# A change to a kernel

A Trainium2 kernel in raw Bass. Each change is traced through the code before it is run; then its result is given, and at the end why.

## The inputs

From the reference program:

~~~python
D_MODEL = 2048
BATCH = 1
SEQ = 256
DEPTH = 1
CHUNK = 64
N_META = 16
Q_BLOCK = 128
EPS = 1e-6
D_SSM = D_MODEL // 2
SSM_GROUP = 16
N_SSM_GROUPS = D_SSM // SSM_GROUP
SSM_STATE = 64
DT_MIN = 1e-3
DT_MAX = 1e-1
MLA_HEADS = 8
QK_NOPE = 128
QK_ROPE = 64
V_HEAD = 128
Q_LORA = 512
KV_LORA = 256
D_ATTN = MLA_HEADS * V_HEAD
ROPE_BASE = 10000.0
D_MIX = D_SSM + D_ATTN
D_IN = D_SSM + Q_LORA + KV_LORA + QK_ROPE
D_FF = 5504
CONV_W = 3
_first_inputs = first_inputs
_narrow_inputs = first_inputs
DEPTH_2 = 2
HEAD_DIM = 128
N_MIXERS = 4
HEADS_PER_MIXER = D_MODEL // HEAD_DIM // N_MIXERS
GROUP_WIDTH = HEADS_PER_MIXER * HEAD_DIM
MIX_WIDTH = N_MIXERS * GROUP_WIDTH
ROPE_THETA = 500000.0
ROPE_FRACTION = 4
NSA_KV_WIDTH = HEAD_DIM
NSA_CMP_BLOCK = 32
NSA_CMP_STRIDE = 16
NSA_CMP_HIDDEN = 256
NSA_SLC_BLOCK = 64
NSA_TOPK = 16
NSA_LOCAL_BLOCKS = 2
NSA_WINDOW = 512
DIFF_QK_DIM = HEAD_DIM // 2
D_FF_2 = 5632
CONV_WIDTH = 3
NEG_INF = -1e30
FORCE_SCORE = 1e9
def setup_inputs(seed=0):
    out = dict(first_inputs(seed))
    for name, value in second_inputs(seed + 1).items():
        if name != "x":
            out[name + "_2"] = value
    return out
def setup_inputs(seed=0):
    import zlib
    import numpy as np
    out = dict(_drawn_inputs(seed))
    spreads = {}
    factors = {'lam_re': 3.229,
     'norm_mix_pre_2': 8.0,
     'norm_mix_post_2': 8.0,
     'norm_mlp_pre_2': 8.0,
     'norm_mlp_post_2': 8.0,
     'nsa_pe_k_2': 8.0,
     'nsa_pe_v_2': 8.0,
     'nsa_cmp_k1_2': 8.0,
     'nsa_cmp_k2_2': 8.0,
     'nsa_cmp_v1_2': 8.0,
     'nsa_cmp_v2_2': 7.11,
     'fox_forget_bias_2': 8.0,
     'diff_lambda_2': 8.0,
     'diff_norm_2': 64.0,
     'mlp_conv_b_2': 28.234}
    for name, (base, spread) in spreads.items():
        noise = np.random.default_rng([zlib.crc32(name.encode()), seed]).standard_normal(out[name].shape)
        drawn = base * np.exp(spread * noise) if base else spread * noise
        out[name] = jnp.asarray(drawn.astype(out[name].dtype))
    for name, factor in factors.items():
        out[name] = (out[name] * factor).astype(out[name].dtype)
    return out
~~~

## The kernel

This version passes the check below. Parts that the changes do not touch are left out, as marked.

~~~python
import math
from contextlib import ExitStack
import concourse.bass as bass
import numpy as np
from concourse import mybir
F32 = mybir.dt.float32
F32R = mybir.dt.float32r
ALU = mybir.AluOpType
ACT = mybir.ActivationFunctionType
P = 128
D = 2048
DC = D // P
TILE = 2048
RAW = 4
EPS = 1e-6
NEG = -1e30
META, SEQ = 16, 256
# ... lines 18 to 37 left out
T2 = SEQ
# ... lines 39 to 42 left out
SCALE_DIFF = 64 ** -0.5
# ... lines 44 to 49 left out
N1 = sum(TILES1.values()) + 2 * sum(PASSES1) + DC * len(PASSES1)
# ... lines 51 to 56 left out
        at = [slots + h for h in range(halves)]
# ... lines 58 to 97 left out
    at = 0
# ... lines 99 to 109 left out
    for name, count, each in (("in", 15, 1), ("sums", 1, 1), ("q_b", 1, 4), ("sums", 1, 1), ("q_b", 2, 4), ("k_b", 1, 8), ("rstd_t", 1, 1),
                              ("rope", 1, 5), ("v_b", 1, 6)):
# ... lines 112 to 117 left out
TK = T1 - META + 2
def back_plan():
    plan, uses, banks = [], {}, 0
    for kind, count, each in (("glu", TILES1["glu"], 0), ("w_out", TILES1["w_out"], 2)):
# ... lines 122 to 125 left out
    at = 0
# ... lines 127 to 134 left out
PLAN1, USE1, USES1 = back_plan()
PLAN2, USE2, USES2 = mixer_plan()
N2 = len(PLAN2)
NM2 = PLAN2.index(("up", 0, TILE, [], None))
FIRST2 = (0, NM2)
# ... lines 140 to 152 left out
V2 = {}
# ... lines 154 to 157 left out
    V2[_name] = _at
# ... lines 159 to 187 left out
        self.issued = 0
        self.serial = 0
        self.stopped = False
    def at(self, name, shape, offset, dtype=F32):
        self.serial += 1
        return self.nc.alloc_sbuf_tensor_at(f"{name}_{self.serial}", shape, dtype, offset=self.base + offset)
R_RAW = 0
R_WHI = R_RAW + RAW * TILE * 4
R_X = R_WHI + RAW * TILE * 4
CH = T1 * 4
R_XN = R_X + 16 * CH
R_F = R_XN + 32 * CH
# ... lines 200 to 202 left out
R_V = R_C + (R_C_SIZE + 31) // 32 * 32
R_S = R_V + (max(NV1, NV2) * 4 + 31) // 32 * 32
R_END = 212864
def build(nc, ins, outs, dbg=None, upto=None):
    ctx = ExitStack()
    with ctx:
        b = Builder(nc, ctx)
        assert R_S + 24000 < R_END, (R_S, R_END)
        sem = lambda n: ctx.enter_context(nc.semaphore(n))
        w_loaded = [sem(f"w_loaded{s}") for s in range(RAW)]
        w_hi = sem("w_hi")
        w_lo = sem("w_lo")
        w_used = sem("w_used")
        bank_free = sem("bank_free")
        stream_sems = [*w_loaded, w_hi, w_lo, w_used, bank_free]
        raw = b.at("raw", [P, RAW, TILE], R_RAW)
        wboth = b.at("w_split", [P, 2, RAW, TILE], R_RAW, F32R)
        wlo, whi = wboth[:, 0, :, :], wboth[:, 1, :, :]
        eps = b.at("eps", [P, 1], R_END - 64)
        unused = b.at("unused", [P, 1], R_END - 32)
        G = [ctx.enter_context(nc.psum_tensor(f"gemm{s}", [P, 512], F32)) for s in range(RAW)]
        A = [ctx.enter_context(nc.psum_tensor(f"att{s}", [P, 512], F32)) for s in range(4)]
# ... lines 225 to 233 left out
            def sem(self, name):
                s = nc.alloc_semaphore(f"{self.name}_{name}")
                self.sems.append(s)
                return s
# ... lines 238 to 248 left out
        xT = b.at("xT", [P, DC, T1], R_X)
# ... lines 250 to 256 left out
        def cst(name, n):
            at = cur["map"][name]
            return c0[:, at:at + n] if at < HEAD else cur["c"][:, at - HEAD:at - HEAD + n]
        NB = TILES1["w_in"] + TILES1["q_b"] + TILES1["kv_b"]
        UB = USES0
# ... lines 262 to 291 left out
        rstd_t = b.at("rstd_kv_tok", [P, 4], R_V + NV1 * 4 + 24)
# ... lines 293 to 347 left out
        tail = slice(META, T1)
# ... lines 349 to 771 left out
                def hi(n):
                    act.wait_ge(w_loaded[slot(n)], 16 * (n // RAW + 1))
                    if n >= RAW:
                        act.wait_ge(w_used, n - (RAW - 1))
                    wide = TILE if n < NB else PLAN1[n - NB][2]
                    act.copy(whi[:, slot(n), 0:wide], raw[:, slot(n), 0:wide]).then_inc(w_hi, 1)
                def root(std, bank_, dim):
                    act.activation(std, bank_[:, 0:T1], ACT.Sqrt, bias=eps[:, 0:1], scale=1.0 / dim).then_inc(rooted, 1)
# ... lines 780 to 946 left out
                def lo(n):
                    wide = TILE if n < NB else PLAN1[n - NB][2]
                    dve.wait_ge(w_hi, n + 1)
                    dve.tensor_tensor(wlo[:, slot(n), 0:wide], raw[:, slot(n), 0:wide], whi[:, slot(n), 0:wide].bitcast(F32),
                                      ALU.subtract).then_inc(w_lo, 1)
# ... lines 952 to 1068 left out
                def low(dst, src, gain_, high):
                    return dve.scalar_tensor_tensor(out=dst, in0=src, scalar=gain_, in1=high.bitcast(F32), op0=ALU.mult, op1=ALU.subtract)
# ... lines 1071 to 1076 left out
                def invert(std, k):
                    dve.wait_ge(rooted, k)
                    return dve.reciprocal(std, std).then_inc(inverted, 1)
# ... lines 1080 to 1142 left out
                dve.tensor_copy(rstd_t[:, 0:3], bank(USE0["rstd_t", 0])[:, 0:3]).then_inc(bank_free, 1)
# ... lines 1144 to 1237 left out
        v2 = b.at("vec2", [P, NV2], R_V)
        R_XT, R_FT = R_XN + 2 * DC * T2 * 4, R_F + 2 * DC * T2 * 4
        by_token = b.at("by_token", [P, 4], R_XT + 992)
        root_t, nought = by_token[:, 0:2], by_token[:, 2:4]
        c2 = b.at("const2", [P, NC2 - HEAD], R_C + 4 * HEAD)
        xp1 = b.at("x_pair1", [P, 2, DC, TK], R_XN, F32R)
        fp1 = b.at("f_pair1", [P, 2, DC, T2], R_F, F32R)
        sq1 = b.at("sq1", [P, 4, TK], R_S + 4 * CH)
# ... lines 1246 to 1252 left out
        ac1 = b.at("acted1", [P, 2, T2], R_S + 21 * CH)
        hid1 = b.at("hidden1", [P, 2, T2], R_S + 23 * CH)
# ... lines 1255 to 1260 stand in the diff
        pass_of1 = lambda j: max(p for p in range(len(PASSES1)) if up_at1[p] <= j)
        last = len(PASSES1) - 1
# ... lines 1263 to 1273 stand in the diff
            gain = lambda name, c: v1[:, V1[name] + c:V1[name] + c + 1]
# ... lines 1275 to 1290 stand in the diff
            def _(pool):
                pool.wait_ge(x_squared, 1)
                for c in range(1, DC):
                    pool.wait_ge(x_squared, c + 1)
# ... lines 1295 to 1303 stand in the diff
                    pe.matmul(out, whi[:, slot(n), at:at + P], hi_, start=start, stop=False)
                    pe.matmul(out, whi[:, slot(n), at:at + P], lo_, start=False, stop=False)
                    return pe.matmul(out, wlo[:, slot(n), at:at + P], hi_, start=False, stop=stop)
# ... lines 1307 to 1312 left out
                def out_step(t, k):
# ... lines 1314 to 1323 stand in the diff
                for t in range(2):
                    pe.wait_ge(w_lo, NB + 5 + t)
                    pe.wait_ge(bank_free, UB + USE1["w_out", t] - 2)
# ... lines 1327 to 1347 left out
                for n in range(NB + 20, N1):
# ... lines 1349 to 1388 left out
                    elif c >= 2:
                        pe.wait_ge(w_hi, n + 1)
                        pe.wait_ge(bank_free, UB + use - 3)
                        for j in range(np_):
                            pair_high(use, n, j, fp1, every)
                        pe.wait_ge(w_lo, n + 1)
# ... lines 1395 to 1414 stand in the diff
                    act.wait_ge(w_loaded[slot(n)], 16 * (n // RAW + 1))
                    act.wait_ge(w_used, n - (RAW - 1))
                    act.copy(whi[:, slot(n), 0:wide_of(n)], raw[:, slot(n), 0:wide_of(n)]).then_inc(w_hi, 1)
                def root(std, bank_, after, count, dim, little=eps):
                    act.wait_ge(after, count)
                    act.activation(std, bank_[:, 0:TK], ACT.Sqrt, bias=little[:, 0:1], scale=1.0 / dim).then_inc(rooted, 1)
# ... lines 1421 to 1448 left out
                for n in range(NB + 20, N1):
# ... lines 1450 to 1455 left out
                    if kind == "up":
# ... lines 1457 to 1466 left out
                        else:
# ... lines 1468 to 1470 left out
                            act.activation(cg1[:, j % 2, :], ug[:, j % 2, TK - T2:TK], ACT.Identity, bias=gain("conv_b", j),
                                           scale=gain("conv2", j)).then_inc(ident, 1)
                    elif k // DC == last:
# ... lines 1474 to 1483 stand in the diff
                    dve.wait_ge(w_hi, n + 1)
                    dve.tensor_tensor(wlo[:, slot(n), 0:wide_of(n)], raw[:, slot(n), 0:wide_of(n)],
                                      whi[:, slot(n), 0:wide_of(n)].bitcast(F32), ALU.subtract).then_inc(w_lo, 1)
                def low(dst, src, gain_, high):
                    return dve.scalar_tensor_tensor(out=dst, in0=src, scalar=gain_, in1=high.bitcast(F32), op0=ALU.mult, op1=ALU.subtract)
# ... lines 1489 to 1491 left out
                def invert(std, count):
                    dve.wait_ge(rooted, count)
                    dve.reciprocal(std, std).then_inc(inverted, 1)
                def low_f(j):
# ... lines 1496 to 1501 stand in the diff
                    dve.wait_ge(w_used, NB + 5 + c)
                    dve.tensor_tensor(a, bank(use)[:, 0:TK], rstd_a[:, :], ALU.mult).then_inc(bank_free, 1)
                    dve.tensor_tensor(s, bank(use + 1)[:, 0:TK], rstd_s[:, :], ALU.mult).then_inc(bank_free, 1)
                    dve.wait_ge(bank_free, UB + use + 2)
# ... lines 1506 to 1531 left out
                for n in range(NB + 20, N1):
# ... lines 1533 to 1569 left out
                        continue
# ... lines 1571 to 1595 stand in the diff
        xp2 = b.at("x_pair2", [P, 2, DC, T2], R_XN, F32R)
        fp2 = b.at("f_pair2", [P, 2, DC, T2], R_F, F32R)
        xh2, xl2, fh2, fl2 = xp2[:, 0, :, :], xp2[:, 1, :, :], fp2[:, 0, :, :], fp2[:, 1, :, :]
        R_FL = R_F + DC * T2 * 4
        R_D = R_S
# ... lines 1601 to 1635 left out
        st = b.at("stats2", [P, 4, 4], R_XT)
        gates = b.at("gates", [P, 2, 12], R_XT + 64)
        flog = b.at("log_forget", [P, 4, 8], R_XT + 192)
        lamb = b.at("lambda", [P, 16], R_XT + 320)
        rstd_t = b.at("rstd_token", [P, 2], R_XT + 960)
        rstd_x = b.at("rstd_x", [P, T2], R_XT + 1024)
        sq_sum = b.at("squares", [P, T2], R_FT + 1024)
        sq = b.at("sq2", [P, 4, T2], R_S)
        sq_x = b.at("sq_x", [P, 8, T2], R_S + 8192)
        scaled_y = b.at("y_scaled", [P, 4, T2], R_S + 4096)
# ... lines 1646 to 1694 left out
        def layer(l):
# ... lines 1696 to 1716 left out
            with Phase(f"layer{l}") as ph:
# ... lines 1718 to 1733 left out
                gain = lambda name, c: v2[:, V2[name] + c:V2[name] + c + 1]
# ... lines 1735 to 1740 stand in the diff
                    for n in range(max(0, b.issued - n0), min(N2 + RAW, n_all - n0)):
                        if n == NM2 + 2 * F2 + 2 * DC + RAW:
                            sp.wait_ge(conv, 4 * F2)
                            sp.dma_start(v2[:, :], ins["vec2"][l + 1]).then_inc(v_loaded, 16)
                        wide = wide_of(n)
                        sp.wait_ge(w_used, n0 + n - (RAW - 1))
                        sp.dma_start(raw[:, slot(n), 0:wide], stream[n0 + n][:, 0:wide]).then_inc(w_loaded[slot(n)], 16)
                    b.issued = min(n0 + N2 + RAW, n_all)
                    sp.wait_ge(v_loaded, 16)
                @ph.block.gpsimd
# ... lines 1751 to 1759 stand in the diff
                    pool.memset(hidh[:, :, :].bitcast(F32), 0.0)
# ... lines 1761 to 1778 left out
                def _(pe):
                    def keep_warm(count, pairs):
                        both = A[3][:, :].rearrange("p (a t) -> p a t", a=2)
                        for _ in range(count):
                            pe.matmul(both, pairs[:, 0, 0, 0:P], pairs[:, :, 0, :], start=True, stop=True, skip_group_check=True)
                    def sum_y(e):
# ... lines 1785 to 1789 left out
                        for i in (DC - 2, DC - 1):
                            if i == DC - 1:
                                keep_warm(3, fp2)
                            pe.wait_ge(y_squared, DC * e + i + 1)
                            for h in range(2):
                                m = pe.matmul(A[0][:, h:h + 1], sq[:, i % 4, h * P:h * P + P], cst("ones", 1), start=False,
# ... lines 1796 to 1802 stand in the diff
                        pe.matmul(both, whi[:, slot(n), k * P:k * P + P], pairs[:, :, k, :], start=(k == 0), stop=False, skip_group_check=True)
                    def pair_low(use, n, k, nk, pairs):
                        return pe.matmul(bank(use)[:, 0:T2], wlo[:, slot(n), k * P:k * P + P], pairs[:, 0, k, :], start=False,
                                         stop=(k == nk - 1), skip_group_check=True)
# ... lines 1807 to 1819 stand in the diff
                            pe.wait_ge(bank_free, u0 + use + i - 3)
# ... lines 1821 to 1827 stand in the diff
                                    pe.matmul(out, whi[:, slot(n + i), at], xh2[:, c, :], start=(c == 0), stop=False)
                                    pe.matmul(out, whi[:, slot(n + i), at], xl2[:, c, :], start=False, stop=False)
                                    m = pe.matmul(out, wlo[:, slot(n + i), at], xh2[:, c, :], start=False, stop=(c == DC - 1))
                                else:
                                    pair_high(use + i, n + i, c, xp2)
                                    m = pair_low(use + i, n + i, c, DC, xp2)
                                if c == DC - 1:
                                    m.then_inc(w_used, 1)
                            if c:
                                sum_x(c - 1, e)
                        sum_x(DC - 1, e)
                    def turn_rstd():
# ... lines 1840 to 1842 left out
                        m.then_inc(r_turned, 1)
# ... lines 1844 to 1850 stand in the diff
                        if u == first_of[0]:
                            pe.wait_ge(bank_free, u0 + USE2["cmp2", 0] + 1)
# ... lines 1853 to 1878 left out
                    def stick(q):
# ... lines 1880 to 1896 left out
                        if 2 <= q < 6:
# ... lines 1898 to 1903 left out
                            pe.matmul(A[3][:, 128:256], v4b[:, 1, h * P:(h + 1) * P], zmask[:, h % 2, 256:STICK], start=False, stop=True,
                                      skip_group_check=True).then_inc(z_value, 1)
                    def side(z):
                        if z is None:
# ... lines 1908 to 1914 stand in the diff
                            scores(s)
# ... lines 1916 to 1928 left out
                    def turn_hidden(a, use):
                        pe.wait_ge(hidden, a + 1)
                        pe.wait_ge(bank_free, u0 + use - 3)
                        for hc in range(2):
                            for part in range(2):
                                m = pe.matmul(bank(use)[:, hc * CMPW:(hc + 1) * CMPW], hidq[:, 256 * part + hc * P:256 * part + (hc + 1) * P],
# ... lines 1935 to 1941 stand in the diff
                        high_first = (kind, k) == ("a", 2)
                        pe.wait_ge(w_hi if kind in ("up", "dn") or high_first else w_lo, n0 + n + 1)
# ... lines 1944 to 1984 left out
                        elif kind == "cmp":
# ... lines 1986 to 1992 stand in the diff
# ... lines 1993 to 2042 left out
                        elif kind == "dn":
# ... lines 2044 to 2067 left out
                                m.then_inc(w_used, 1)
# ... lines 2069 to 2075 stand in the diff
                    def hi(n):
                        if n0 + n >= n_all:
                            return
                        wide = wide_of(n)
                        act.wait_ge(w_loaded[slot(n)], 16 * ((n0 + n) // RAW + 1))
                        act.wait_ge(w_used, n0 + n - (RAW - 1))
                        act.copy(whi[:, slot(n), 0:wide], raw[:, slot(n), 0:wide]).then_inc(w_hi, 1)
# ... lines 2083 to 2165 left out
                    def root(std, sums, after, count):
                        act.wait_ge(after, count)
                        act.activation(std, sums, ACT.Sqrt, bias=eps[:, 0:1], scale=1.0 / D).then_inc(rooted, 1)
# ... lines 2169 to 2173 left out
                    def join(e):
                        if e == 0:
                            act.activation(root_t, A[0][:, 0:2], ACT.Sqrt, bias=eps[:, 0:1], scale=1.0 / D).then_inc(rooted, 1)
                        else:
                            root(root_t, A[0][:, 0:2], y_summed, 2)
                        hi(FIRST2[e] + 2)
                        pre = ("mix_pre", "mlp_pre")[e]
# ... lines 2181 to 2192 stand in the diff
                            act.wait_ge(conv, 2 * k)
# ... lines 2194 to 2208 left out
                    def high_f(j):
# ... lines 2210 to 2216 stand in the diff
                                hi(n + 4)
# ... lines 2218 to 2252 left out
                def _(dve):
                    def lo(n):
                        if n0 + n >= n_all:
                            return
                        wide = wide_of(n)
                        dve.wait_ge(w_hi, n0 + n + 1)
                        dve.tensor_tensor(wlo[:, slot(n), 0:wide], raw[:, slot(n), 0:wide],
                                          whi[:, slot(n), 0:wide].bitcast(F32), ALU.subtract).then_inc(w_lo, 1)
# ... lines 2261 to 2277 left out
                            dve.tensor_tensor(sel[:, :], cst("ident", CMPW)[0:2 * CMPW], cst("ident", 2 * CMPW)[0:2 * CMPW, CMPW:2 * CMPW], ALU.add)
# ... lines 2279 to 2414 left out
                            stick(q)
# ... lines 2416 to 2422 stand in the diff
                        at = slice(h * TILE // parts, (h + 1) * TILE // parts)
                        dve.wait_ge(w_hi, n0 + n + 1)
                        return dve.tensor_tensor(wlo[:, slot(n), at], raw[:, slot(n), at], whi[:, slot(n), at].bitcast(F32), ALU.subtract)
                    def invert(std, count):
# ... lines 2427 to 2443 stand in the diff
                            if c == 1:
                                low_x(0, e)
                            if c >= 3:
                                low_x(c - 2, e)
                        low_x(DC - 2, e)
# ... lines 2449 to 2455 stand in the diff
                        dve.tensor_tensor(fl2[:, at, :], hid[:, j % 2, :], fh2[:, at, :].bitcast(F32), ALU.subtract).then_inc(f_low, 1)
                    def up(n, k):
# ... lines 2458 to 2464 left out
                        dve.wait_ge(u_copied, k + 1)
# ... lines 2466 to 2472 stand in the diff
                        if k == 2:
# ... lines 2474 to 2488 left out
                    def gather(c, e):
                        if c >= 3:
                            dve.wait_ge(gathered, (DC - 3) * e + c - 2)
                        dve.wait_ge(y_squared, DC * e + c)
                        dve.tensor_tensor(sq_sum[:, :], sq_sum[:, :], sq[:, (c - 1) % 4, :], ALU.add).then_inc(gathered, 1)
# ... lines 2494 to 2507 left out
                    def evac(n, kind, k):
                        use = USE2[kind, k]
# ... lines 2510 to 2516 stand in the diff
                            elif k < 6:
# ... lines 2518 to 2521 left out
                        elif kind in ("b", "c", "d"):
# ... lines 2523 to 2527 left out
                            else:
# ... lines 2529 to 2535 stand in the diff
                            if kind == "bv":
# ... lines 2537 to 2548 left out
                    def split_hidden(a):
# ... lines 2550 to 2553 left out
                        dve.tensor_tensor(hidl[:, 2 * a:2 * a + 2, 0:CMPW], turned_, hidh[:, 2 * a:2 * a + 2, 0:CMPW].bitcast(F32),
                                          ALU.subtract).then_inc(hidden_lo, 1)
# ... lines 2556 to 2562 stand in the diff
                            continue
                        late = kind == "dn" and k >= len(PASSES2) * DC - 2
                        if n not in FIRST2 and n - 1 not in FIRST2 and not late and kind != "w2":
# ... lines 2566 to 2571 stand in the diff
                                lo(n + 2)
# ... lines 2573 to 2579 stand in the diff
                            side(z)
# ... lines 2581 to 2655 left out
def _cols(w, first, count, width=P, nk=DC):
# ... lines 2657 to 2690 left out
        tiles["at"] = [_pack(token, [j * P for j in range(k, min(k + 7, DC))], slice(0, TOKW)) for k in range(0, DC, 7)]
        values = lambda at: [_pack(w, [(4 * k + j) * P for j in range(4)], slice(at + 1024, at + 1536)) for k in range(4)]
        for kind, at in (("d", 4368), ("c", 2828), ("b", 1292)):
# ... lines 2694 to 2738 left out
    last = np.zeros_like(vec2[0])
# ... lines 2740 to 2762 left out
    eye, ones = np.eye(P, dtype=f), np.ones((P, P), f)
# ... lines 2764 to 2813 left out
~~~

## The check

Each version is built for the chip and then run in the instruction-level simulator with its race detector on. The run must end, and the outputs must be finite and agree with the reference within bounds. A version can fail by a data race, a semaphore race, a deadlock, NaN or inf, wrong values, a read of memory that it has not written, or a refusal by the build. The simulator fills memory that was never written with NaN and refuses most reads of bytes that still belong to an earlier tile.

## Change 1, to the kernel above

~~~diff
--- before.py
+++ after.py
@@ -1255,6 +1255,14 @@
         sq_sum1 = b.at("squares1", [P, T2], R_S + 25 * CH)
         sqx1 = b.at("squares_x1", [P, TK], R_S + 25 * CH)
         y2 = b.at("y2", [P, DC, T2], R_Y)
+        xp0 = b.at("x_pair0", [P, 2, DC, T2], R_XN, F32R)
+        both_gains = b.at("both_gains", [P, DC], R_FT)
+        sq_g = b.at("squares_gained", [P, 4, T2], R_S + 8 * CH)
+        sq_g_sum = b.at("squares_gained_sum", [P, T2], R_S + 12 * CH)
+        rstd_tok0 = b.at("rstd_token0", [P, 2], R_XT + 960)
+        eps_tok0 = b.at("eps_token0", [P, 2], R_XT + 968)
+        rstd_x0 = b.at("rstd_x0", [P, T2], R_XT + 1024)
+        by_post = b.at("by_post", [P, T2], R_S + 20480)
         U1 = UB + USES1
         F1 = sum(PASSES1)
         up_at1 = [sum(PASSES1[:p]) for p in range(len(PASSES1))]
@@ -1263,11 +1271,14 @@
         with Phase("back") as ph:
             (a_high, a_low, s_high, s_low, a_squared, a_added, a_summed, squared, summed, x_done,
              x_high, x_low, x_squared, x_summed, rooted, inverted, parted, u_copied, u_added, u_scaled, ident, conv, acted,
-             hid_done, f_high, f_low, halved, y_squared, gathered, y_summed, v_loaded, c_loaded, x_added) = (ph.sem(k) for k in (
+             hid_done, f_high, f_low, halved, y_squared, gathered, v_loaded, c_loaded, x_added, gains_made, n_high, n_low,
+             g_squared, g_gathered, t_summed, t_biased, t_rooted, t_inverted, t_spread, t_kept) = (ph.sem(k) for k in (
                  "a_high", "a_low", "s_high", "s_low", "a_squared", "a_added", "a_summed",
                  "squared", "summed", "x_done", "x_high", "x_low", "x_squared", "x_summed", "rooted", "inverted", "parted",
                  "u_copied", "u_added", "u_scaled", "ident", "conv", "acted", "hid_done", "f_high", "f_low", "halved",
-                 "y_squared", "gathered", "y_summed", "v_loaded", "c_loaded", "x_added"))
+                 "y_squared", "gathered", "v_loaded", "c_loaded", "x_added", "gains_made", "n_high", "n_low", "g_squared", "g_gathered",
+                 "t_summed", "t_biased", "t_rooted", "t_inverted", "t_spread", "t_kept"))
+            gain2 = lambda name, c: v2[:, V2[name] + c:V2[name] + c + 1]
             slot = lambda n: n % RAW
             bank = lambda use: G[(UB + use) % 4]
             wide_of = lambda n: PLAN1[n - NB][2] if n < N1 else PLAN2[n - N1][2]
@@ -1275,16 +1286,16 @@
             @ph.block.sync
             def _(sp):
                 clear_old(sp)
-                for n in range(b.issued, N1 + RAW):
+                for n in range(b.issued, N1 + RAW + 1):
                     if n == NB + 24 + RAW:
                         sp.dma_start(c2[:, :], ins["const2"][:, HEAD:NC2]).then_inc(c_loaded, 16)
-                    if n == N1 - DC + 2 + RAW:
+                    if n == N1 - DC + RAW:
                         sp.wait_ge(conv, 2 * F1)
                         sp.wait_ge(ident, F1)
                         sp.dma_start(v2[:, :], ins["vec2"][0]).then_inc(v_loaded, 16)
                     sp.wait_ge(w_used, n - (RAW - 1))
                     sp.dma_start(raw[:, slot(n), 0:wide_of(n)], stream[n][:, 0:wide_of(n)]).then_inc(w_loaded[slot(n)], 16)
-                b.issued = N1 + RAW
+                b.issued = N1 + RAW + 1
                 sp.wait_ge(v_loaded, 16)
                 sp.wait_ge(c_loaded, 16)
             @ph.block.gpsimd
@@ -1295,9 +1306,12 @@
                     if c >= 2:
                         pool.wait_ge(x_added, c - 1)
                     pool.tensor_tensor(sqx1[:, :], sqx1[:, :], sq1[:, c % 4, :], ALU.add).then_inc(x_added, 1)
-                for c in range(DC):
-                    pool.wait_ge(bank_free, UB + USE1["dn", DC * last + c] + 1)
-                    pool.memset(xT[:, c, tail], 0.0)
+                pool.wait_ge(g_squared, 1)
+                for c in range(1, DC):
+                    pool.wait_ge(g_squared, c + 1)
+                    if c >= 2:
+                        pool.wait_ge(g_gathered, c - 1)
+                    pool.tensor_tensor(sq_g_sum[:, :], sq_g_sum[:, :], sq_g[:, c % 4, :], ALU.add).then_inc(g_gathered, 1)
             @ph.block.tensor
             def _(pe):
                 def split_step(out, n, at, left, hi_, lo_, start, stop):
@@ -1314,10 +1328,6 @@
                     half = 1 if k < 8 else 0
                     out = bank(USE1["w_out", t] + half)[:, 0:TK]
                     return split_step(out, NB + 4 + t, k * P, None, op1[:, 0, k, :], op1[:, 1, k, :], k % 8 == 0, k % 8 == 7)
-                def keep_warm(count):
-                    for _ in range(count):
-                        pe.matmul(A[3][:, :].rearrange("p (a t) -> p a t", a=2), fp1[:, 0, 0, 0:P], fp1[:, :, 0, :], start=True, stop=True,
-                                  skip_group_check=True)
                 def sum_s(c):
                     pe.wait_ge(squared, c + 1)
                     pe.matmul(A[0][:, 0:TK], cst("ones", 128), sq1[:, c % 4, :], start=(c == 0), stop=(c == 7)).then_inc(summed, 1)
@@ -1395,20 +1405,38 @@
                         for j in range(np_):
                             m = pair_low(use, n, j, np_, fp1, every)
                         m.then_inc(w_used, 1)
-                    if p == last and c == DC - 1:
-                        pe.wait_ge(gathered, DC - 3)
-                        pe.matmul(A[0][:, 0:2], cst("ident", P), nought, start=True, stop=False, skip_group_check=True)
-                        for h in range(2):
-                            pe.matmul(A[0][:, h:h + 1], sq_sum1[:, h * P:h * P + P], cst("ones", 1), start=False, stop=False,
-                                      skip_group_check=True)
-                        for i in (DC - 2, DC - 1):
-                            if i == DC - 1:
-                                keep_warm(3)
-                            pe.wait_ge(y_squared, i + 1)
+                pe.wait_ge(w_hi, N1 + 1)
+                pe.wait_ge(bank_free, U1 + USE2["a", 0] - 3)
+                out = bank(USES1 + USE2["a", 0])[:, 0:T2]
+                for c in range(DC - 1):
+                    pe.wait_ge(n_low, c + 1)
+                    pe.matmul(out, whi[:, slot(N1), c * P:c * P + P], xp0[:, 0, c, :], start=(c == 0), stop=False)
+                    pe.matmul(out, whi[:, slot(N1), c * P:c * P + P], xp0[:, 1, c, :], start=False, stop=False)
+                pe.wait_ge(w_lo, N1 + 1)
+                for c in range(DC - 1):
+                    pe.matmul(out, wlo[:, slot(N1), c * P:c * P + P], xp0[:, 0, c, :], start=False, stop=False)
+                pe.wait_ge(n_low, DC)
+                split_step(out, N1, (DC - 1) * P, None, xp0[:, 0, DC - 1, :], xp0[:, 1, DC - 1, :], False, True).then_inc(w_used, 1)
+                pe.wait_ge(w_lo, N1 + 2)
+                pe.wait_ge(bank_free, U1 + USE2["a", 1] - 3)
+                out = bank(USES1 + USE2["a", 1])[:, 0:T2]
+                for c in range(DC):
+                    if c == 1:
+                        pe.wait_ge(gathered, DC - 1)
+                        pe.wait_ge(g_gathered, DC - 1)
+                        for i, squares in enumerate((sq_sum1, sq_g_sum)):
                             for h in range(2):
-                                m = pe.matmul(A[0][:, h:h + 1], sq1[:, i % 4, h * P:h * P + P], cst("ones", 1), start=False,
-                                              stop=(i == DC - 1), skip_group_check=True)
-                            m.then_inc(y_summed, 1)
+                                m = pe.matmul(A[0][:, 2 * i + h:2 * i + h + 1], squares[:, h * P:h * P + P], cst("ones", 1), start=True, stop=True)
+                        m.then_inc(t_summed, 1)
+                    if c == 12:
+                        pe.wait_ge(t_inverted, 2)
+                        for i, column in enumerate((rstd_tok0, root_t)):
+                            for h in range(2):
+                                m = pe.matmul(A[1 + i][:, h * P:h * P + P], column[:, h:h + 1].to_broadcast([P, P]), cst("ident", P),
+                                              start=True, stop=True)
+                            m.then_inc(t_spread, 1)
+                    m = split_step(out, N1 + 1, c * P, None, xp0[:, 0, c, :], xp0[:, 1, c, :], c == 0, c == DC - 1)
+                m.then_inc(w_used, 1)
             @ph.block.scalar
             def _(act):
                 def hi(n):
@@ -1474,10 +1502,27 @@
                         c = k % DC
                         if c == 0:
                             act.activation(unused[:, :], eps[:, :], ACT.Sqrt)
+                            act.wait_ge(gains_made, 1)
                         act.wait_ge(bank_free, UB + use + 1)
+                        act.activation(xp0[:, 0, c, :], xT[:, c, tail], ACT.Copy, scale=both_gains[:, c:c + 1]).then_inc(n_high, 1)
                         if c >= 5:
                             act.wait_ge(gathered, c - 4)
-                        act.activation(sq_sum1[:, :] if c == 0 else sq1[:, c % 4, 0:T2], y2[:, c, :], ACT.Square).then_inc(y_squared, 1)
+                            act.wait_ge(g_gathered, c - 4)
+                        act.activation(sq_sum1[:, :] if c == 0 else sq1[:, c % 4, 0:T2], xT[:, c, tail], ACT.Square).then_inc(y_squared, 1)
+                        act.activation(sq_g_sum[:, :] if c == 0 else sq_g[:, c % 4, :], xT[:, c, tail], ACT.Square,
+                                       scale=gain2("carry", c)).then_inc(g_squared, 1)
+                hi(N1 + 2)
+                act.wait_ge(t_summed, 1)
+                act.activation(root_t, A[0][:, 0:2], ACT.Sqrt, bias=eps[:, 0:1], scale=1.0 / D).then_inc(t_rooted, 1)
+                act.wait_ge(t_biased, 1)
+                for h in range(2):
+                    act.activation(rstd_tok0[:, h:h + 1], A[0][:, 2 + h:3 + h], ACT.Sqrt, bias=eps_tok0[:, h:h + 1],
+                                   scale=1.0 / D).then_inc(t_rooted, 1)
+                hi(N1 + 3)
+                act.wait_ge(t_spread, 1)
+                act.activation(rstd_x0[:, :], A[1][:, 0:T2], ACT.Copy).then_inc(t_kept, 1)
+                act.wait_ge(t_spread, 2)
+                act.activation(by_post[:, :], A[2][:, 0:T2], ACT.Copy).then_inc(t_kept, 1)
             @ph.block.vector
             def _(dve):
                 def lo(n):
@@ -1496,6 +1541,14 @@
                     dve.wait_ge(f_high, j + 1)
                     at = j - up_at1[pass_of1(j)]
                     dve.tensor_tensor(fp1[:, 1, at, :], hid1[:, j % 2, :], fp1[:, 0, at, :].bitcast(F32), ALU.subtract).then_inc(f_low, 1)
+                def next_low(c):
+                    dve.wait_ge(n_high, c + 1)
+                    low(xp0[:, 1, c, :], xT[:, c, tail], both_gains[:, c:c + 1], xp0[:, 0, c, :]).then_inc(n_low, 1)
+                def gather(c):
+                    dve.wait_ge(y_squared, c + 1)
+                    if c >= 2:
+                        dve.wait_ge(gathered, c - 1)
+                    dve.tensor_tensor(sq_sum1[:, :], sq_sum1[:, :], sq1[:, c % 4, 0:T2], ALU.add).then_inc(gathered, 1)
                 def out_evac(c):
                     use = USE1["w_out", c]
                     s, a = by_rms[:, 2 * (c % 2), :], by_rms[:, 2 * (c % 2) + 1, :]
@@ -1571,25 +1624,35 @@
                     p, c = divmod(k, DC)
                     if p < last or c < DC - 2:
                         lo(n + 2)
-                    x = xT[:, c, tail]
-                    y = x if p < last else y2[:, c, :]
+                    y = x = xT[:, c, tail]
                     if p == last and c == 0:
                         dve.memset(nought, 0.0)
+                        dve.wait_ge(v_loaded, 16)
+                        dve.tensor_tensor(both_gains[:, :], v2[:, V2["carry"]:V2["carry"] + DC], v2[:, V2["mix_pre"]:V2["mix_pre"] + DC],
+                                          ALU.mult).then_inc(gains_made, 1)
                     dve.wait_ge(w_used, n + 1)
                     dve.tensor_tensor(y, x, bank(use)[:, 0:T2], ALU.add).then_inc(halved, 1)
                     dve.wait_ge(halved, k + 1)
                     dve.tensor_tensor(y, y, bank(use)[:, T2:2 * T2], ALU.add).then_inc(bank_free, 1)
-                    if p == last and 2 <= c < DC - 1:
-                        if c >= 3:
-                            dve.wait_ge(gathered, c - 2)
-                        dve.wait_ge(y_squared, c)
-                        dve.tensor_tensor(sq_sum1[:, :], sq_sum1[:, :], sq1[:, (c - 1) % 4, 0:T2], ALU.add).then_inc(gathered, 1)
-                    if p == last and c == DC - 2:
-                        lo(n + 2)
-                    if p == last and c == DC - 1:
-                        dve.wait_ge(w_hi, n + 3)
-                        dve.tensor_tensor(wlo[:, slot(n + 2), 0:TILE // 2], raw[:, slot(n + 2), 0:TILE // 2],
-                                          whi[:, slot(n + 2), 0:TILE // 2].bitcast(F32), ALU.subtract)
+                    if p == last:
+                        if 1 <= c < DC - 1:
+                            next_low(c - 1)
+                        if c >= 2:
+                            gather(c - 1)
+                        if c == DC - 2:
+                            lo(n + 2)
+                            next_low(c)
+                next_low(DC - 1)
+                lo(N1 + 1)
+                gather(DC - 1)
+                lo(N1 + 2)
+                dve.wait_ge(t_summed, 1)
+                dve.tensor_scalar(eps_tok0[:, :], A[0][:, 0:2], EPS / D, EPS * EPS, ALU.mult, ALU.add).then_inc(t_biased, 1)
+                dve.wait_ge(t_rooted, 1)
+                dve.reciprocal(root_t, root_t).then_inc(t_inverted, 1)
+                dve.wait_ge(t_rooted, 3)
+                dve.reciprocal(rstd_tok0[:, :], rstd_tok0[:, :]).then_inc(t_inverted, 1)
+                lo(N1 + 3)
         cur.update(c=c2, map=C2)
         X = lambda i: (xT[:, i, META:T1] if isinstance(i, int)
                        else xT[:, bass.ds(i, 1), META:T1].rearrange("p o t -> p (o t)"))
@@ -1735,6 +1798,8 @@
                 up_at = [sum(PASSES2[:p]) for p in range(len(PASSES2))]
                 pass_of = lambda j: max(p for p in range(len(PASSES2)) if up_at[p] <= j)
                 F2 = sum(PASSES2)
+                JOINS = (0, 1) if l else (1,)
+                nth = JOINS.index
                 @ph.block.sync
                 def _(sp):
                     clear_old(sp)
@@ -1751,9 +1816,10 @@
                 def _(pool):
                     def join(e):
                         for c in range(1, DC):
-                            pool.wait_ge(scaled, DC * e + c + 1)
+                            pool.wait_ge(scaled, DC * nth(e) + c + 1)
                             pool.tensor_tensor(X(c), X(c), scaled_y[:, c % 4, :], ALU.add).then_inc(joined, 1)
-                    join(0)
+                    if 0 in JOINS:
+                        join(0)
                     pool.memset(kvc[:, :, T2:T1], 0.0)
                     for a in range(2):
                         pool.memset(tbp[a][:, 1024:BW].bitcast(F32), 0.0)
@@ -1796,7 +1862,7 @@
                                               stop=(i == DC - 1), skip_group_check=True)
                             m.then_inc(y_summed, 1)
                     def sum_x(c, e):
-                        pe.wait_ge(x_squared, DC * e + c + 1)
+                        pe.wait_ge(x_squared, DC * nth(e) + c + 1)
                         pe.matmul(A[1][:, 0:T2], cst("ones", 128), sq_x[:, c % 8, :], start=(c == 0), stop=(c == DC - 1)).then_inc(x_summed, 1)
                     def pair_high(use, n, k, pairs):
                         both = bank(use)[:, :].rearrange("p (a t) -> p a t", a=2)
@@ -1807,13 +1873,12 @@
                     def join(e):
                         n = FIRST2[e]
                         use = USE2[PLAN2[n][:2]]
-                        ready = fp1 if (l, e) == (0, 0) else fp2
-                        keep_warm(2, ready)
-                        pe.wait_ge(inverted, 2 * e + 1)
+                        keep_warm(2, fp2)
+                        pe.wait_ge(inverted, 2 * nth(e) + 1)
                         for i in range(2):
                             m = pe.matmul(A[2][:, i * P:i * P + P], root_t[:, i:i + 1].to_broadcast([P, P]), cst("ident", P), start=True, stop=True)
                         m.then_inc(spread, 1)
-                        keep_warm(8, ready)
+                        keep_warm(8, fp2)
                         for i in range(2):
                             if i == 0:
                                 pe.wait_ge(w_lo, n0 + n + 1)
@@ -1821,7 +1886,7 @@
                         for c in range(DC):
                             if c == 12:
                                 pe.wait_ge(w_lo, n0 + n + 2)
-                            pe.wait_ge(x_low, DC * e + c + 1)
+                            pe.wait_ge(x_low, DC * nth(e) + c + 1)
                             for i in range(2):
                                 if e == 0:
                                     out, at = bank(use + i)[:, 0:T2], slice(c * P, (c + 1) * P)
@@ -1844,7 +1909,8 @@
                     def scores(u):
                         x = units[u]
                         if u == first_of[3]:
-                            pe.wait_ge(rooted, 2)
+                            if 0 in JOINS:
+                                pe.wait_ge(rooted, 2)
                             pe.wait_ge(lm, 3)
                             pe.wait_ge(bank_free, u0 + USE2["dv", 0] + 2)
                             pe.wait_ge(halves, 2)
@@ -1908,7 +1974,8 @@
                             return
                         if z == 10:
                             pe.wait_ge(lm, 1)
-                            pe.wait_ge(rooted, 2)
+                            if 0 in JOINS:
+                                pe.wait_ge(rooted, 2)
                             pe.matmul(A[1][:, 0:2], cst("ones", 128), lamb[:, 0:2], start=True, stop=True).then_inc(lm, 1)
                         s = z - Z_UNIT
                         if 0 <= s < U:
@@ -1935,7 +2002,7 @@
                                               sel[:, :], start=(part == 0), stop=(part == 1))
                         m.then_inc(hidden_t, 1)
                     for n, (kind, k, wide, mid, end) in enumerate(PLAN2):
-                        if n in FIRST2:
+                        if n in FIRST2 and FIRST2.index(n) in JOINS:
                             join(FIRST2.index(n))
                         if n in FIRST2 or n - 1 in FIRST2:
                             continue
@@ -1986,7 +2053,7 @@
                             a, q = divmod(k, 4)
                             if q == 0:
                                 pe.wait_ge(low, a + 1)
-                            if k == 4:
+                            if k == 4 and 0 in JOINS:
                                 pe.wait_ge(r_turned, 2)
                             both = A[2 + a][:, :].rearrange("p (a t) -> p a t", a=2)
                             for j in range(8):
@@ -2069,7 +2136,7 @@
                             if p == len(PASSES2) - 1 and c == DC - 1:
                                 sum_y(1)
                         side(end)
-                        if n == 3:
+                        if n == 3 and 0 in JOINS:
                             turn_rstd()
                 @ph.block.scalar
                 def _(act):
@@ -2181,12 +2248,12 @@
                         for c in range(DC):
                             if c == 12:
                                 hi(FIRST2[e] + 3)
-                            act.wait_ge(joined, DC * e + c + 1)
+                            act.wait_ge(joined, DC * nth(e) + c + 1)
                             act.activation(xh2[:, c, :], X(c), ACT.Copy, scale=gain(pre, c)).then_inc(x_high, 1)
                             if c >= 8:
-                                act.wait_ge(x_summed, DC * e + c - 7)
+                                act.wait_ge(x_summed, DC * nth(e) + c - 7)
                             act.activation(sq_x[:, c % 8, :], X(c), ACT.Square).then_inc(x_squared, 1)
-                        root(rstd_x[:, :], A[1][:, 0:T2], x_summed, DC * e + DC)
+                        root(rstd_x[:, :], A[1][:, 0:T2], x_summed, DC * nth(e) + DC)
                     def up(n, k):
                         j, odd = divmod(k, 2)
                         if odd:
@@ -2210,7 +2277,7 @@
                         act.wait_ge(hid_done, j + 1)
                         act.activation(fh2[:, j - up_at[pass_of(j)], :], hid[:, j % 2, :], ACT.Copy).then_inc(f_high, 1)
                     for n, (kind, k, wide, mid, end) in enumerate(PLAN2):
-                        if n in FIRST2:
+                        if n in FIRST2 and FIRST2.index(n) in JOINS:
                             join(FIRST2.index(n))
                             if kind == "up":
                                 act.activation(unused[:, :], eps[:, :], ACT.Gelu_apprx_tanh)
@@ -2416,7 +2483,7 @@
                     def scaled_out(dst, out, scale):
                         return dve.scalar_tensor_tensor(out=dst, in0=out, scalar=scale, in1=rstd_x[:, :], op0=ALU.mult, op1=ALU.mult)
                     def low_x(c, e):
-                        dve.wait_ge(x_high, DC * e + c + 1)
+                        dve.wait_ge(x_high, DC * nth(e) + c + 1)
                         dve.scalar_tensor_tensor(out=xl2[:, c, :], in0=X(c), scalar=gain(("mix_pre", "mlp_pre")[e], c),
                                                  in1=xh2[:, c, :].bitcast(F32), op0=ALU.mult, op1=ALU.subtract).then_inc(x_low, 1)
                     def split_part(n, h, parts):
@@ -2427,17 +2494,17 @@
                         dve.wait_ge(rooted, count)
                         dve.reciprocal(std, std).then_inc(inverted, 1)
                     def join(e):
-                        invert(root_t, 2 * e + 1)
+                        invert(root_t, 2 * nth(e) + 1)
                         split_part(FIRST2[e] + 1, 2, 4)
-                        dve.wait_ge(spread, e + 1)
+                        dve.wait_ge(spread, nth(e) + 1)
                         post = ("carry", "mix_post")[e]
                         for c in range(DC):
-                            if DC * e + c >= 4:
-                                dve.wait_ge(joined, DC * e + c - 3)
+                            if DC * nth(e) + c >= 4:
+                                dve.wait_ge(joined, DC * nth(e) + c - 3)
                             dve.scalar_tensor_tensor(out=scaled_y[:, c % 4, :], in0=y2[:, c, :], scalar=gain(post, c), in1=A[2][:, 0:T2],
                                                      op0=ALU.mult, op1=ALU.mult).then_inc(scaled, 1)
                             if c == 0:
-                                dve.wait_ge(scaled, DC * e + 1)
+                                dve.wait_ge(scaled, DC * nth(e) + 1)
                                 dve.tensor_tensor(X(0), X(0), scaled_y[:, 0, :], ALU.add).then_inc(joined, 1)
                             if c == 7:
                                 split_part(FIRST2[e] + 1, 3, 4).then_inc(w_lo, 1)
@@ -2449,7 +2516,7 @@
                         low_x(DC - 1, e)
                         lo(FIRST2[e] + 2)
                         lo(FIRST2[e] + 3)
-                        invert(rstd_x[:, :], 2 * e + 2)
+                        invert(rstd_x[:, :], 2 * nth(e) + 2)
                     def low_f(j):
                         dve.wait_ge(f_high, j + 1)
                         at = j - up_at[pass_of(j)]
@@ -2466,7 +2533,7 @@
                         dve.tensor_tensor(u, bank(use)[:, 0:T2], u, ALU.add).then_inc(bank_free, 1)
                         dve.wait_ge(bank_free, u0 + use + 1)
                         if k == 0:
-                            dve.wait_ge(inverted, 4)
+                            dve.wait_ge(inverted, 2 * nth(1) + 2)
                         dve.tensor_tensor(u, u, rstd_x[:, :], ALU.mult).then_inc(u_scaled, 1)
                         if not odd and j not in up_at:
                             low_f(j - 1)
@@ -2510,7 +2577,7 @@
                         dve.wait_ge(w_used, n0 + n + 1)
                         out = bank(use)[:, 0:T2]
                         if kind == "a":
-                            if k == 0:
+                            if k == 0 and 0 in JOINS:
                                 dve.wait_ge(inverted, 2)
                             if k < 2:
                                 m = dve.tensor_tensor(kvc[:, k, 0:T2], out, rstd_x[:, :], ALU.mult)
@@ -2529,7 +2596,8 @@
                                 m = dve.tensor_tensor(k4[:, k - 4, :], out, rstd_x[:, :], ALU.mult)
                             m.then_inc(bank_free, 1)
                         elif kind == "at" and k == 2:
-                            dve.wait_ge(r_turned, 2)
+                            if 0 in JOINS:
+                                dve.wait_ge(r_turned, 2)
                             for e in range(2):
                                 dve.tensor_scalar(tok[:, e, :], bank(use + e)[:, 0:TOKW], rstd_t[:, e:e + 1], None, ALU.mult).then_inc(bank_free, 1)
                         elif kind in ("bv", "cv", "dv") and k == 3:
@@ -2556,7 +2624,7 @@
                         dve.wait_ge(bank_free, u0 + USE2["turn", a])
                         dve.sem_inc(bank_free, 1)
                     for n, (kind, k, wide, mid, end) in enumerate(PLAN2):
-                        if n in FIRST2:
+                        if n in FIRST2 and FIRST2.index(n) in JOINS:
                             join(FIRST2.index(n))
                         if kind == "up":
                             up(n, k)
@@ -2566,6 +2634,10 @@
                             if len(mid) == 2:
                                 side(mid[0])
                             lo(n + 2)
+                        if 0 not in JOINS and 2 <= n < 10:
+                            for c in (2 * n - 4, 2 * n - 3):
+                                dve.scalar_tensor_tensor(out=X(c), in0=X(c), scalar=gain("carry", c), in1=by_post[:, :],
+                                                         op0=ALU.mult, op1=ALU.mult)
                         if kind == "dn":
                             down(n, k)
                             if late and n < N2 - 1:
@@ -2573,7 +2645,7 @@
                             elif late and n0 + N2 < n_all:
                                 split_part(n + 2, 0, 2)
                             continue
-                        if n == 4:
+                        if n == 4 and 0 in JOINS:
                             dve.wait_ge(r_turned, 1)
                             dve.tensor_copy(rstd_t[:, :], A[3][:, 0:2]).then_inc(r_turned, 1)
                         for z in mid[-1:]:
~~~

### Trace

1. Hunks in order.
- Buffers: xp0 (R_XN), both_gains (R_FT), sq_g and sq_g_sum (R_S+8·CH, +12·CH), rstd_tok0, eps_tok0, rstd_x0 (R_XT+960, 968, 1024), by_post (R_S+20480).
- Back semaphores: y_summed dropped, eleven added; gain2 added.
- SP: one more tile, v2 loaded two tiles earlier.
- Pool: xT memset replaced by a sum of gained squares.
- PE: keep_warm and y sums removed; tiles N1 and N1+1 multiplied in back; statistics in A[0], spreads in A[1], A[2].
- ACT: xp0 highs, two squares, roots, hi(N1+2), hi(N1+3).
- DVE: gains, next_low, gather, lo(N1+1..N1+3), reciprocals; y in place in xT.
- Layer: JOINS and nth, join(0) skipped for l=0, waits made conditional, DVE scales X by carry and by_post at n=2..9.

2. Addresses. CH = 272·4 = 1088 and TK = 258. sq1 ends at 4352+4128 = 8480, below sq_g at 8704. sq_g ends at 12800; sq_g_sum is 13056..14080. by_post is 20480..21504, below ac1 at 22848; hid1 starts at 25024, sq_sum1 at 27200. xp1 covers R_XN..+33024, reaching R_XT+256, below offset 960. rstd_tok0 960..968, eps_tok0 968..976, by_token 992..1008 and rstd_x0 1024..2048 are disjoint; 32768+2048 = 34816 = 32·CH, the end of the R_XN region. fp1 ends at R_FT, so both_gains does not meet it. Buffers of lines 1246 to 1252 and 1601 to 1635 are left out, so by_post's later neighbours cannot be checked.

3. Is the algebra right? With S = sum y² and G = sum (carry·y)², r = 1/sqrt(S/D+EPS). The normed x has factor r/sqrt(r²G/D+EPS) = 1/sqrt(G/D + EPS·S/D + EPS²). The code sets eps_tok0 = S·EPS/D + EPS·EPS and takes Sqrt(G/D + eps_tok0). This agrees. xp0 holds y·carry·mix_pre, and rstd_x0 and rstd_tok0 sit at rstd_x's and rstd_token's bytes. `X(c)` becomes y·carry·r, the value that 0 + scaled y gave before.

4. Can SP's earlier v2 load deadlock? It precedes tile N1-DC+4 and waits for conv 2·F1 and ident F1. All up tiles are below N1-DC and already loaded, so both counts arrive. DVE waits for v_loaded at dn c=0, which PE has no part in beyond earlier tiles. SP's last tile N1+4 needs w_used N1+1, met by the `split_step(... False, True).then_inc(w_used, 1)` of tile N1. The layer resumes at n=5.

5. The last dn pass. c=0: DVE makes both_gains, adds, increments bank_free; ACT waits gains_made, writes xp0[0], sq_sum1 and sq_g_sum. c=1: DVE runs next_low(0), which waits n_high 1. ACT got there through gains_made and bank_free, so both inputs are ordered. c=8: ACT wants gathered 4 and g_gathered 4 before writing slot 0, last read by additions number 4. DVE runs gather(4) at its c=5, so no cycle forms. c=14: next_low(13), gather(13), lo(N1), next_low(14). c=15: gather(14). Tail: next_low(15), lo(N1+1), gather(15). n_low reaches 16, gathered and g_gathered 15, the counts PE waits for.

6. Does xp0 overwrite xp1 too soon? ACT writes xp0[0] after the first last-pass dn tile is evacuated. The Trainium skill states that matmuls complete in program order, so the up matmuls that read xp1 have ended.

7. PE tail. bank_free U1+USE2["a", 0]-3 is reached by the dn evacuations. The first group starts at c=0 and stops only in the closing split_step; no other start falls in its G bank. At c=1 of the next tile PE writes A[0] columns 0..3, each a complete group of one matmul; clearing bits leaves earlier columns' data. "ones" and "ident" were used here by the removed sums, after the c2 load. At c=12 PE waits t_inverted 2. DVE first needs lo(N1+2), hence hi(N1+2), which needs w_used N1-1 only; t_summed came at c=1; the root, bias and three-root chain then closes. No cycle.

8. Do two engines read A[0] together? ACT's `act.activation(root_t, A[0][:, 0:2]` and DVE's `dve.tensor_scalar(eps_tok0[:, :], A[0][:, 0:2]` both wait only for t_summed 1. The Trainium skill says reads by ScalarE and VectorE of one bank × quadrant collide on the chip. Nothing orders this pair. There is no write among them, so it is not an ordinary data race. By schedule, DVE issues gather(15), which t_summed needs, and then lo(N1+2) over 2048 fp32 columns, about 2.3 µs, before its read. ACT has finished hi(N1+2) before that lo can start, so it reads soon after t_summed. Overlap is unlikely but is not excluded by a semaphore. ACT's later reads of columns 2 and 3 follow t_biased.

9. Hand-over. t_kept has no waiter. The removed y_summed had none in back either, while layer 0's first ACT read of A[0] at e==0 waited for nothing. That implies a boundary between phases; Phase itself is left out. nought is still set by its memset. Back leaves w_hi and w_lo at N1+4; the layer's DVE skips n=0 and 1 and calls lo(4) at n=2. Back leaves w_used at N1+2, which evacuation of n=0 and n=1 asks for.

10. Renumbered counts for l=0: join(1) has nth 0, so invert waits 1 and 2, scaled c+1, joined c-3 from c=4, up waits inverted 2. The printed waits for rooted 2, r_turned and inverted 2 are all conditional. With l=1 nth(e)=e, the old numbers. y_summed 2 in join(1) is untouched and fed by left-out code.

11. X scaling. n=2..9 gives c = 0..15 once each. Pool's join(1) reads X(c) after scaled increments from later DVE work with many waits between. Pool's memsets of kvc, tbp and hidh now run at phase start; their addresses are left out, so an overlap with by_post cannot be shown.

12. Weighing. Counts, banks, algebra and hand-over agree. The riskiest access is the pair of A[0] reads: `dve.wait_ge(t_summed, 1)` fixes the values, and lo(N1+2) ahead of it can separate the reads only in time. Second is by_post's unseen neighbours. The forecast is a pass, with a PSUM conflict as the leading alternative.

Verdict before the run: it passes the check (chance of passing: 69 in 100).

### Result

The version was refused by the build.

~~~text
AssertionError: SBUF tensor eps_token0_97_3933 offset=133192 not aligned to 32
  line 2882, in kernel: build(nc, ins, out)
  line 1263, in build: eps_tok0 = b.at("eps_token0", [P, 2], R_XT + 968)
  line 193, in at: return self.nc.alloc_sbuf_tensor_at(f"{name}_{self.serial}", shape, dtype, offset=self.base + offset)
~~~

## Trying a fix

The build refuses `eps_tok0`, the tensor named eps_token0, because its offset 133192 is not a multiple of 32. That offset is R_XT + 968 plus the base, so R_XT with the base is 132224, or 4132·32. The added 968 is 30·32 + 8, which leaves a remainder of 8. The change set this off by placing `eps_tok0` directly behind the 8 bytes of `rstd_tok0`. Step 2 checked only that the ranges are disjoint. The other new tensors start at aligned places: 960, 1024, 20480, 8·1088 = 8704 and 12·1088 = 13056, besides R_XN and R_FT. A repair has to supply 8 bytes without a separate unaligned allocation. One `[P, 4]` tensor at 960, sliced as `by_token` is, keeps the same 16 bytes and claims no further place that left-out buffers might use.

~~~diff
--- before.py
+++ after.py
@@ -1260,6 +1260,6 @@
         sq_g = b.at("squares_gained", [P, 4, T2], R_S + 8 * CH)
         sq_g_sum = b.at("squares_gained_sum", [P, T2], R_S + 12 * CH)
-        rstd_tok0 = b.at("rstd_token0", [P, 2], R_XT + 960)
-        eps_tok0 = b.at("eps_token0", [P, 2], R_XT + 968)
+        tok0 = b.at("token0", [P, 4], R_XT + 960)
+        rstd_tok0, eps_tok0 = tok0[:, 0:2], tok0[:, 2:4]
         rstd_x0 = b.at("rstd_x0", [P, T2], R_XT + 1024)
         by_post = b.at("by_post", [P, T2], R_S + 20480)
~~~

The only allocation now starts at R_XT + 960, which is aligned and was accepted for `rstd_tok0`. The slices keep both values at the planned bytes, end at 976 below `by_token`, and take the same indexing as `root_t`. No semaphore count or order changes. The refusal came before any simulation, so a hidden fault may show: the two unordered reads of A[0], the unseen neighbours of `by_post`, or layer reads of bytes that back wrote under another tensor name. Chance of passing: 62 in 100.

The patched version failed with a data race.

~~~text
PsumBankConflict: PSUM bank conflict (core 0): Activation READ(att0) and the earlier DVE READ(att0) both use PSUM bank 4, partitions 0-31, and nothing orders them: the earlier instruction is DVE instruction #1150 and engine Activation is only synchronized with DVE instructions through #1148. Two engines may not access one 2048-byte PSUM bank within the same 32-partition quadrant at the same time, reads included and whether or not their bytes overlap (here partitions 0-127 on DVE and 0-127 on Activation): the bank is one single-ported RAM per partition and the hardware does not arbitrate. On trn2 the NEFF runs to completion and NRT reports TRAINIUM_NC_ERROR_TYPE_PSUM_COLLISION (NRT_EXEC_COMPLETED_WITH_ERR, code 1004), a colliding read can return corrupted data and a colliding Activation or DVE write is mostly dropped; measured for every pairing of a PE write, an Activation read or write and a DVE read or write in one block, clean across quadrants and across banks. Order the two with a semaphore wait, or put them on different banks. (neuron-cc's scheduler fences such pairs, in a pass c
~~~

### A second try, on top of the first

The alignment fault is gone, and the collision of step 8, which it hid, now shows. The message, cut at its end, names an Activation read of att0 after DVE read #1150, with Activation synchronized only through #1148. Counted from the tail of DVE, those numbers fit `gather(DC - 1)` as #1148, `lo(N1 + 2)` as #1149 and the `tensor_scalar` on `A[0][:, 0:2]` as #1150. Activation knows #1148 through `t_summed`, so its read is the root of `A[0][:, 0:2]`; its two later reads wait for `t_biased`. The repair has to order the pair or put the two reads on different banks. The root needs nothing from DVE after `t_summed`, so DVE can wait for `t_rooted` 1 before `tensor_scalar`, and `t_biased` keeps the later reads behind it. The same hand-over reads `rstd_x`, `rstd_t` and `xp2` through tensors that back wrote under other names; likely refused as an earlier tile's bytes, these now share one tensor each.

~~~diff
--- before.py
+++ after.py
@@ -1647,7 +1647,6 @@
                 gather(DC - 1)
                 lo(N1 + 2)
-                dve.wait_ge(t_summed, 1)
+                dve.wait_ge(t_rooted, 1)
                 dve.tensor_scalar(eps_tok0[:, :], A[0][:, 0:2], EPS / D, EPS * EPS, ALU.mult, ALU.add).then_inc(t_biased, 1)
-                dve.wait_ge(t_rooted, 1)
                 dve.reciprocal(root_t, root_t).then_inc(t_inverted, 1)
                 dve.wait_ge(t_rooted, 3)
@@ -1657,5 +1656,5 @@
         X = lambda i: (xT[:, i, META:T1] if isinstance(i, int)
                        else xT[:, bass.ds(i, 1), META:T1].rearrange("p o t -> p (o t)"))
-        xp2 = b.at("x_pair2", [P, 2, DC, T2], R_XN, F32R)
+        xp2 = xp0
         fp2 = b.at("f_pair2", [P, 2, DC, T2], R_F, F32R)
         xh2, xl2, fh2, fl2 = xp2[:, 0, :, :], xp2[:, 1, :, :], fp2[:, 0, :, :], fp2[:, 1, :, :]
@@ -1701,6 +1700,6 @@
         flog = b.at("log_forget", [P, 4, 8], R_XT + 192)
         lamb = b.at("lambda", [P, 16], R_XT + 320)
-        rstd_t = b.at("rstd_token", [P, 2], R_XT + 960)
-        rstd_x = b.at("rstd_x", [P, T2], R_XT + 1024)
+        rstd_t = rstd_tok0
+        rstd_x = rstd_x0
         sq_sum = b.at("squares", [P, T2], R_FT + 1024)
         sq = b.at("sq2", [P, 4, T2], R_S)
~~~

The first root waits for `t_summed`, so `t_rooted` 1 carries PE's writes to DVE as well. The chain is root, `tensor_scalar`, two roots, reciprocals; it has no cycle and no count changes. `root_t` is still read only after its root. The shared tensors have the same addresses, shapes and dtypes as before, so they add no space. What remains is the layer, which has not been simulated: `by_post` beside left-out buffers, and left-out waits that counted join(0). Chance of passing: 66 in 100.

The patched version passed the check.

The run confirms that the aligned allocation builds and that waiting for `t_rooted` 1 orders the reads of A[0]; the patched version was not run on a chip. It cures both reported faults. It gives up the overlap of DVE's `tensor_scalar` with ACT's first root and no part of the change. No run tested the shared `xp2`, `rstd_t` and `rstd_x` alone, so their need is not proven.

## Why change 1 failed

The allocation message gives the first rule: an SBUF tensor that `b.at` places at an explicit offset must start on a multiple of 32. Before the change the small statistics beside these bytes were kept as slices of one tensor: `by_token` starts at an aligned place, and `root_t` and `nought` are parts of it.

The second rule, given by the bank conflict, is that two engines may not access one PSUM bank in the same quadrant, reads included, unless something orders them. The version before the change had no DVE read of A[0] at this place.

On a chip. The build refuses this version, so no program exists and nothing reaches a chip.

The trace in hindsight. Step 2 visited the place and passed it. It set down "eps_tok0 968..976" and tested that ranges do not meet; the start was assumed legal. The code rounds to 32 on purpose: `(R_C_SIZE + 31) // 32 * 32`, with `eps` and `unused` 32 bytes apart although each holds 4.

Step 8 saw truly that no semaphore orders ACT's and DVE's reads of A[0], and step 12 then let the time between them count as separation. The run after the first try refused exactly that pair.

Step 3 took rstd_x0 at rstd_x's bytes as sufficient. The layer would have read `rstd_x`, `rstd_t` and `xp2` as new allocations over bytes written under other names. The check lists reads of bytes that still belong to an earlier tile as refused, so this was a likely further risk. The patched version no longer has it, but no run showed it as a fault.

To carry over. When a change places a small tensor at a hand-written SBUF offset, check the start against the allocator's 32-byte alignment as well as the range against its neighbours. When two engines access one PSUM bank in the same quadrant, reads included, something must order them, such as a semaphore wait; a gap in expected time does not.
